# A change to a kernel

A Trainium2 kernel in raw Bass. Each change is traced through the code before it is run; then its result is given, and at the end why.

## The inputs

From the reference program:

~~~python
D_MODEL = 2048
BATCH = 1
SEQ = 512
DEPTH = 1
DEC_BATCH = 8
DEC_SEQ = 1
PAST_LEN = 4096
PAGE_SIZE = 128
N_GROUPS = 4
G_WIDTH = D_MODEL // N_GROUPS
A_CONV = 3
RET_HEADS = 4
RET_DK = G_WIDTH // RET_HEADS
RET_DV = G_WIDTH // RET_HEADS
RET_CHUNK = 128
ROPE_BASE = 10000.0
RWKV_HEAD = 64
RWKV_HEADS = G_WIDTH // RWKV_HEAD
W_LORA = 64
A_LORA = 64
G_LORA = 128
SHIFT_W = 3 * G_WIDTH + W_LORA + A_LORA + G_LORA
RWKV_GN_EPS = 64e-5
D_CONV = 31
N_MEM = 256
XA_HEADS = 4
XA_HD = D_MODEL // XA_HEADS
D_FF = 4 * D_MODEL
A_COLS = 3 * G_WIDTH
B_COLS = 4 * G_WIDTH
C_COLS = SHIFT_W
D_COLS = 2 * G_WIDTH
P_IN = A_COLS + B_COLS + C_COLS + D_COLS
EPS = 1e-6
kernel_name = 'hybrid_parallel_groups_decoder_step'
~~~

The reference program's inputs, by name, type and shape:

~~~text
x_prompt: float32 [1, 512, 2048]
x_sample: float32 [8, 1, 2048]
mem_prompt: float32 [1, 256, 2048]
state_conv_a: float32 [1, 8, 2, 512]
state_ret: float32 [1, 8, 4, 128, 128]
state_shift: float32 [1, 8, 1792]
state_wkv: float32 [1, 8, 8, 64, 64]
state_conv_d: float32 [1, 8, 30, 512]
cache_mem_k: float32 [1, 8, 256, 4, 512]
cache_mem_v: float32 [1, 8, 256, 4, 512]
g_mix: float32 [1, 2048]
w_in: float32 [1, 2048, 6400]
conv_a_w: float32 [1, 3, 512]
mu_c: float32 [1, 1792]
w0: float32 [1, 512]
w2: float32 [1, 64, 512]
a0: float32 [1, 512]
a2: float32 [1, 64, 512]
g2: float32 [1, 128, 512]
k_k: float32 [1, 512]
k_a: float32 [1, 512]
r_k: float32 [1, 512]
lnx_g: float32 [1, 512]
lnx_b: float32 [1, 512]
conv_d_w: float32 [1, 31, 512]
conv_d_b: float32 [1, 512]
ln_d_g: float32 [1, 512]
ln_d_b: float32 [1, 512]
w_out: float32 [1, 2048, 2048]
g_xa: float32 [1, 2048]
g_mem: float32 [1, 2048]
wq_x: float32 [1, 2048, 2048]
wk_x: float32 [1, 2048, 2048]
wv_x: float32 [1, 2048, 2048]
wo_x: float32 [1, 2048, 2048]
g_mlp: float32 [1, 2048]
w_up: float32 [1, 2048, 8192]
w_down: float32 [1, 8192, 2048]
g_final: float32 [2048]
~~~

## The kernel

This version passes the check below. Parts that the changes do not touch are left out, as marked.

~~~python
from contextlib import ExitStack
import numpy as np
import concourse.bass as bass
from concourse import mybir
F32 = mybir.dt.float32
F32R = mybir.dt.float32r
ACT = mybir.ActivationFunctionType
ALU = mybir.AluOpType
AX = mybir.AxisListType.X
P = 128
DM = 2048
KT = DM // P
NP = 512
NS = 8
T = NP + NS
H2 = T // 2
NM = 256
G = 512
GT = G // P
UK = 8
RING = 4
NA_T, NB_T, NC_T, ND_T = 12, 16, 14, 8
IN_T = NA_T + NB_T + NC_T + ND_T
C0, B0, D0, A0 = 0, NC_T, NC_T + NB_T, NC_T + NB_T + ND_T
FB = 8
FT = 4 * DM // P // FB
U_KV = 0
U_IN = U_KV + 2 * 2 * KT
U_OUT = U_IN + 2 * IN_T
U_Q = U_OUT + 2 * KT
U_O = U_Q + 2 * KT
U_MLP = U_O + 2 * KT
UNITS = U_MLP + FB * (2 * FT + KT)
CH = 64
LEVELS = 6
RC = 128
# ... lines 37 to 46 left out
PRM_W = _col
def constants():
# ... lines 49 to 54 left out
    blk = np.zeros((P, P), f)
# ... lines 56 to 90 left out
CST = {}
_col = 0
for _n, _a in constants().items():
    CST[_n] = (_col, _a.shape[1])
    _col += _a.shape[1]
CST_W = _col
W_COLS = 38400
# ... lines 98 to 101 left out
OFF_STG = OFF_SQ + 2 * T
OFF_MISC = OFF_STG + 2 * T
# ... lines 104 to 106 left out
class Lane:
    def __init__(self, eng, sem):
        self.eng, self.sem, self.n, self.base = eng, sem, 0, 0
    def done(self, ins):
        self.n += 1
        ins.then_inc(self.sem, 1)
        self.eng.wait_ge(self.sem, self.base + self.n)
    def tell(self, ins, sem, value):
        ins.then_inc(sem, 1)
        self.eng.wait_ge(sem, value)
def program(nc, A, O):
    ctx = ExitStack()
    with ctx:
        sems = {}
        def S(name):
            if name not in sems:
                sems[name] = ctx.enter_context(nc.semaphore(name))
            return sems[name]
        def at(kind, name):
            parts = ("mem", "x", "o", "m", "f") if kind in ("sq", "acc") else ("mem", "x", "y", "o", "a", "m")
            return parts.index(name) * (KT + (kind == "acc"))
        def sb(name, shape, dt=F32):
            return ctx.enter_context(nc.sbuf_tensor(name, shape, dt))
        raw = sb("raw", [P, RING, UK * P])
        hi = sb("hi", [P, RING, UK * P], F32R)
        lo = sb("lo", [P, RING, UK * P], F32R)
        prm = sb("prm", [P, PRM_W])
        ident, ones, swap, blk, eye2 = (sb(n, [P, CST[n][1]]) for n in ("ident", "ones", "swap", "blk", "eye2"))
        m_lt, m_le, m_lv, notfirst, epst = (sb(n, [P, CST[n][1]]) for n in ("m_lt", "m_le", "m_lv", "notfirst", "eps"))
        with nc.sbuf_tensor("work", [P, W_COLS], F32) as work:
            pass
# ... lines 138 to 145 stand in the diff
        def wk(off, *dims):
            n = int(np.prod(dims))
            v = work[:, off:off + n]
            if len(dims) == 2:
                v = v.rearrange("p (a b) -> p a b", a=dims[0])
            if len(dims) == 3:
                v = v.rearrange("p (a b c) -> p a b c", a=dims[0], b=dims[1])
            if len(dims) == 4:
                v = v.rearrange("p (a b c d) -> p a b c d", a=dims[0], b=dims[1], c=dims[2])
            return v
        def pr(name, j):
# ... lines 157 to 162 stand in the diff
        stg = wk(OFF_STG, 2, T)
        Y = wk(OFF_Y, KT, T)
        def halves(ap):
            return ap.rearrange("p (h t) -> p h t", h=2)
        def tile(ap, n):
            if isinstance(n, int):
                return ap[:, n, :]
            return ap[:, bass.ds(n, 1), :].rearrange("p a t -> p (a t)")
        def gphalf(par):
            return gp[:, par, :, 0:H2]
        raw_landed = [S(f"raw_landed{s}") for s in range(RING)]
        hi_ready, lo_ready, unit_done, evac = S("hi_ready"), S("lo_ready"), S("unit_done"), S("evac")
        two_halves = ((0, H2), (H2, T))
        def norm_pe(pe, tag, lhsT, src, sqt, joint):
            pe.wait_ge(S(tag + "_src"), 1)
            mean, var = (0, "_mean", src), (2, "_var", sqt)
            steps = [(j, *x) for x in (mean, var) for j in range(GT)] if joint else [(j, *x) for j in range(GT) for x in (mean, var)]
            for j, bank, sem, m in steps:
                if bank == 0 and not joint and j:
                    pe.wait_ge(S(tag + "_xc"), j)
                if bank == 2:
                    pe.wait_ge(S(tag + "_sq"), j + 1)
                    if not joint and j:
                        pe.wait_ge(S(tag + "_std"), j)
                for h, (c0, c1) in enumerate(two_halves):
                    last = nc.tensor.matmul(mp[:, bank + h, 0:H2], lhsT[:, :], m[:, j, c0:c1],
# ... lines 189 to 191 left out
        def norm_act(act, tag, src, sqt, n, eps, joint):
            for j in range(GT):
                act.wait_ge(S(tag + "_xc"), j + 1)
                nc.scalar.activation(sqt[:, j, :], src[:, j, :], ACT.Square).then_inc(S(tag + "_sq"), 1)
                if not joint:
                    act.wait_ge(S(tag + "_var"), j + 1)
                    nc.scalar.activation(halves(sqt[:, j, :]), mp[:, 2:4, 0:H2], ACT.Sqrt, scale=1.0 / n,
                                         bias=epst[:, eps:eps + 1]).then_inc(S(tag + "_std"), 1)
            if joint:
                act.wait_ge(S(tag + "_var"), 1)
                nc.scalar.activation(halves(sqt[:, 0, :]), mp[:, 2:4, 0:H2], ACT.Sqrt, scale=1.0 / n,
                                     bias=epst[:, eps:eps + 1]).then_inc(S(tag + "_std"), 1)
        def norm_dve(dve, lane, tag, src, sqt, n, joint):
            for j in range(GT):
                dve.wait_ge(S(tag + "_mean"), 1 if joint else j + 1)
                nc.vector.scalar_tensor_tensor(out=halves(src[:, j, :]), in0=mp[:, 0:2, 0:H2], scalar=-1.0 / n,
                                               in1=halves(src[:, j, :]), op0=ALU.mult, op1=ALU.add).then_inc(S(tag + "_xc"), 1)
# ... lines 209 to 227 left out
        def d_act(act, lane):
            act.dma_start(d_in, pt[:, D0:D0 + ND_T, :]).then_inc(S("d_loaded"), 16)
            for j in range(GT):
                act.dma_start(d_us[:, j, :, 0:TAPS - 1], A["st_d"][:, j, :, :]).then_inc(S("d_loaded"), 16)
# ... lines 232 to 234 left out
            act.dma_start(O["conv_d_p"], d_up[:, :, NP:NP + TAPS - 1]).then_inc(S("mix_stored"), 16)
            for j in range(GT):
                act.dma_start(O["conv_d_s"][:, j, :, :], d_us[:, j, :, 1:TAPS]).then_inc(S("mix_stored"), 16)
# ... lines 238 to 240 left out
        def d_dve(dve, lane):
# ... lines 242 to 249 left out
            for k in range(TAPS):
                for j in range(GT):
                    x, c = d_up[:, j, k:k + NP], d_c[:, j, 0:NP]
                    w = prm[:, w0 + j * TAPS + k:w0 + j * TAPS + k + 1]
                    if k == 0:
                        ins = nc.vector.tensor_scalar(c, x, w, pr("conv_d_b", j), ALU.mult, ALU.add)
                    else:
                        dve.wait_ge(lane.sem, first + (k - 1) * GT + j + 1)
                        ins = nc.vector.scalar_tensor_tensor(out=c, in0=x, scalar=w, in1=c, op0=ALU.mult, op1=ALU.add)
                    ins.then_inc(lane.sem, 1)
                    lane.n += 1
            for j in range(GT):
                w = prm[:, w0 + j * TAPS:w0 + (j + 1) * TAPS]
                for b in range(NS):
                    ins = nc.vector.tensor_tensor(d_w[:, j, b, :], d_us[:, j, b, :], w, ALU.mult)
                    ins.then_inc(lane.sem, 1)
# ... lines 266 to 268 left out
            for j in range(GT):
                ins = nc.vector.tensor_scalar(d_c[:, j, NP:], d_c[:, j, NP:], pr("conv_d_b", j), None, ALU.add)
# ... lines 271 to 274 left out
            for j in range(GT):
                ins = nc.vector.tensor_scalar(d_c[:, j, :], d_c[:, j, :], pr("ln_d_g", j), pr("ln_d_b", j), ALU.mult, ALU.add)
# ... lines 277 to 284 left out
        def a_act(act, lane):
            act.dma_start(a_in, pt[:, A0:A0 + NA_T, :]).then_inc(S("a_loaded"), 16)
            act.dma_start(a_us[:, :, 0:2, :], A["st_a"]).then_inc(S("a_loaded"), 16)
            act.wait_ge(S("a_u"), 3)
            act.dma_start(O["conv_a_p"], a_up[:, :, NP:NP + 2]).then_inc(S("mix_stored"), 16)
            act.dma_start(O["conv_a_s"], a_us[:, :, 1:3, :]).then_inc(S("mix_stored"), 16)
# ... lines 291 to 323 left out
        def b_act(act, lane):
# ... lines 325 to 328 left out
            for n, t in (("cos", b_cos), ("sin", b_sin), ("dmat", wk(9360, 512)), ("qdec", wk(9872, 512)),
                         ("kdec", wk(10384, 512)), ("sel", wk(10896, 1024))):
                c, w = CST[n]
                act.dma_start(t, A["consts"][:, c:c + w]).then_inc(S("b_loaded"), 16)
            act.wait_ge(S("b_rotated"), 1)
            act.dma_start(b_st, A["st_ret"]).then_inc(S("b_st_loaded"), 16)
            act.wait_ge(S("b_st_loaded"), 16)
            for h in range(GT):
                nc.scalar.activation(b_st[:, :, h, :], b_st[:, :, h, :], ACT.Copy, scale=gam[h]).then_inc(S("b_st_dec"), 1)
            act.wait_ge(S("b_s_final"), 1)
            act.dma_start(O["ret_p"], b_s).then_inc(S("mix_stored"), 16)
            act.wait_ge(S("b_st_new"), NS * GT)
            act.dma_start(O["ret_s"], b_st).then_inc(S("mix_stored"), 16)
# ... lines 342 to 401 left out
        def b_dve(dve, lane):
            dve.wait_ge(S("b_loaded"), 16 * 7)
            for j in range(2 * GT):
                dve.wait_ge(S("b_swapped"), j + 1)
                nc.vector.tensor_tensor(halves(b_rot[:, j, :]), mp[:, (j % 2) * 2:(j % 2) * 2 + 2, 0:H2], halves(b_sin), ALU.mult).then_inc(S("b_sw"), 1)
# ... lines 407 to 412 left out
            for c in range(nchunk):
                cs = slice(c * RC, (c + 1) * RC)
                ins = nc.vector.tensor_tensor(b_qd[:, :, cs], b_q[:, :, cs], b_qdec, ALU.mult)
# ... lines 416 to 426 left out
            for c in range(nchunk):
                dve.wait_ge(S("b_kv"), c + 1)
                for h in range(GT):
                    if c == 0:
                        ins = nc.vector.tensor_copy(b_s[:, h, :], mp[:, 2, h * P:(h + 1) * P])
                    else:
                        ins = nc.vector.scalar_tensor_tensor(out=b_s[:, h, :], in0=b_s[:, h, :], scalar=gam[h] ** RC,
# ... lines 434 to 442 left out
            for b in range(NS):
                dve.wait_ge(S("b_vb"), b + 1)
                for h in range(GT):
                    nc.vector.scalar_tensor_tensor(out=b_st[:, b, h, :], in0=mp[:, 2 + b % 2, h * P:(h + 1) * P],
                                                   scalar=b_k[:, h, NP + b:NP + b + 1], in1=b_st[:, b, h, :],
                                                   op0=ALU.mult, op1=ALU.add).then_inc(S("b_st_new"), 1)
# ... lines 449 to 612 left out
        def c_dve(dve, lane):
# ... lines 614 to 670 left out
            for i in range(0, NP // CH):
                ts = bass.ds(i * CH, CH)
                dve.wait_ge(S("c_g"), i * 3 + 3)
                for x, a, g in ((x_kk, c_kk, g_ex), (x_b, c_a, g_iv), (x_k, c_k, g_iv), (x_v, c_v, None)):
                    for h in range(2):
                        ps, cs_ = slice(64 * h, 64 * h + 64), slice(CH * h, CH * h + CH)
                        if g is None:
                            ins = V.tensor_copy(x[ps, :, cs_], a[ps, :, ts])
                        else:
                            ins = V.tensor_tensor(x[ps, :, cs_], a[ps, :, ts], g[ps, :, :], ALU.mult)
                        ins.then_inc(S("c_x"), 1)
# ... lines 682 to 695 left out
                V.tensor_tensor(x_Al, x_A, over(m_lv[:, 0:P], GT, P), ALU.mult).then_inc(S("c_A0"), 1)
                dve.wait_ge(S("c_A0"), i + 1)
                V.tensor_tensor(x_MT, eye4, x_Al, ALU.subtract).then_inc(S("c_M"), 1)
# ... lines 699 to 702 left out
                V.tensor_tensor(x_M, eye4, bank(0, GT, P), ALU.subtract).then_inc(S("c_M"), 1)
                per = 2 * LEVELS - 1
                dve.wait_ge(S("c_M"), i * per + 1)
                for l in range(1, LEVELS):
                    V.tensor_tensor(x_Al, x_A, over(m_lv[:, l * P:(l + 1) * P], GT, P), ALU.mult).then_inc(S("c_Al"), 1)
                    dve.wait_ge(S("c_M"), i * per + 2 * l)
                    if l < LEVELS - 1:
                        dve.wait_ge(S("c_Z"), i * (per - 2) + (2 * l))
                        V.tensor_tensor(x_M, x_M, bank(1, GT, P), ALU.subtract).then_inc(S("c_M"), 1)
                    else:
                        dve.wait_ge(S("c_Z"), i * (per - 2) + (2 * l - 1))
                    V.tensor_tensor(x_MT, x_MT, bank(2, GT, P), ALU.subtract).then_inc(S("c_M"), 1)
# ... lines 715 to 717 left out
                for p in range(GT):
                    V.scalar_tensor_tensor(out=x_F[:, p, :], in0=ident[:, :], scalar=g_in[:, p, CH - 1:CH], in1=mp[:, 2, p * P:(p + 1) * P],
                                           op0=ALU.mult, op1=ALU.subtract).then_inc(S("c_Fc"), 1)
                dve.wait_ge(S("c_R"), i + 1)
                V.tensor_tensor(r_e, r_d, bank(0, GT, CH), ALU.subtract).then_inc(S("c_Re"), 1)
# ... lines 723 to 726 left out
                V.tensor_tensor(c_S, bank(2, GT, P), x_H, ALU.add).then_inc(S("c_state"), 1)
# ... lines 728 to 743 left out
        def act_mix(act, lane):
            act.wait_ge(S("stored0"), 16 * (2 * KT + IN_T) // 2 + 16)
            act.wait_ge(S("stored1"), 16 * (2 * KT + IN_T) // 2 + 16)
# ... lines 747 to 775 left out
        def act_attn(act, lane):
            act.wait_ge(unit_done, U_O)
            act.wait_ge(evac, 2 * KT + IN_T + 2 * KT + 2)
            act.dma_start(v_t, O["mem_v"]).then_inc(S("kv_loaded"), 16)
            act.dma_start(k_t, O["mem_k"]).then_inc(S("kv_loaded"), 16)
            for h in range(4):
                act.wait_ge(S("t_bias"), h + 1)
                for t in range(NP // P):
                    nc.scalar.activation(p_r[:, t, :], mp[:, t // 2, (t % 2) * NM:(t % 2 + 1) * NM], ACT.Exp, scale=XA_SCALE,
                                         bias=p_m[:, 1, t:t + 1], accum_out=p_m[:, 2, t:t + 1]).then_inc(S("t_exp"), 1)
            act.wait_ge(S("v_nat"), 8)
            for n in range(2 * NS):
                if n >= 2:
                    act.wait_ge(S("cache_used"), n - 1)
                act.dma_start(s_kv[n % 2], A["cache_k" if n < NS else "cache_v"][n % NS]).then_inc(S(f"cache_loaded{n % 2}"), 16)
# ... lines 791 to 794 left out
        def pe_attn(pe):
# ... lines 796 to 804 left out
            pe.wait_ge(evac, 2 * KT + IN_T + 2 * KT + 2)
# ... lines 806 to 856 left out
        def dve_attn(dve, lane):
# ... lines 858 to 876 left out
            lane.done(V.tensor_reduce(s_m[0:32, 0:1], mp[0:32, 2, 0:NM], AX, ALU.max))
            lane.tell(V.tensor_scalar(s_m[0:32, 1:2], s_m[0:32, 0:1], -XA_SCALE, None, ALU.mult), S("s_bias"), 1)
            dve.wait_ge(S("s_exp"), 1)
            lane.done(V.reciprocal(s_m[0:32, 2:3], s_m[0:32, 2:3]))
# ... lines 881 to 888 left out
        def _(sp):
            def load(w, n, u, s):
                sp.wait_ge(hi_ready, u - (RING - 1))
                sp.wait_ge(lo_ready, u - (RING - 1))
                sp.dma_start(raw[:, s, :], w[bass.ds(n, 1)].rearrange("a p n -> (a p) n")).then_inc(raw_landed[s], 16)
            for s in range(RING):
                sp.dma_start(raw[:, s, :], A["w_k"][s]).then_inc(raw_landed[s], 16)
            for name, u0, first in (("w_k", U_KV, 1), ("w_v", U_KV + 2 * KT, 0), ("w_in", U_IN, 0), ("w_out", U_OUT, 0),
                                    ("w_q", U_Q, 0), ("w_o", U_O, 0)):
                for i in range(first, A[name].shape[0] // RING):
                    for s in range(RING):
                        load(A[name], i * RING + s, i * RING + (u0 + s), s)
            for f in range(0, FB):
                u = f * (2 * FT + KT)
                for i in range(0, 2 * FT // RING):
                    for s in range(RING):
                        load(A["w_up"], f * (2 * FT) + i * RING + s, u + i * RING + (U_MLP + s), s)
                for i in range(0, KT // RING):
                    for s in range(RING):
                        load(A["w_down"], f * KT + i * RING + s, u + i * RING + (U_MLP + 2 * FT + s), s)
        @block.gpsimd
        def _(pool):
            for i in range(0, UNITS // RING):
                for s in range(RING):
                    pool.wait_ge(hi_ready, i * RING + (s + 1))
# ... lines 914 to 978 stand in the diff
            lane = Lane(act, S("act_lane"))
            def split(i, ubase, s):
                act.wait_ge(raw_landed[s], i * 16 + 16 * (ubase // RING + 1))
                if not (isinstance(i, int) and ubase + RING * i < RING):
                    act.wait_ge(unit_done, i * RING + (ubase + s - (RING - 1)))
                nc.scalar.activation(hi[:, s, :], raw[:, s, :], ACT.Copy).then_inc(hi_ready, 1)
            def squares_and_hi(name, src, n, g, do_sq=True):
                for k in range(KT):
                    if k >= 2 and do_sq:
                        act.wait_ge(S("acc"), k + at("acc", name))
                    if do_sq:
# ... lines 990 to 1015 stand in the diff
                        split(i, u0 + RING, 2 * s)
# ... lines 1017 to 1069 stand in the diff
                        for q in range(2):
                            split(f * (per // RING) + (j + 1), U_MLP, 2 * s + q)
                        act.wait_ge(evac, f * (FT + KT) + (t0 + 2 * j + s + 3))
                        act.wait_ge(S("ul"), f * FT + (2 * j + s + 1))
                        nc.scalar.activation(usq[:, s, :], hid[:, s, :], ACT.Square).then_inc(S("usq"), 1)
                        act.wait_ge(S("usq"), f * FT + (2 * j + s + 1))
                        nc.scalar.activation(uh[:, 2 * j + s, :], usq[:, s, :], ACT.Copy).then_inc(S("uh"), 1)
                for j in range(KT // 4):
                    if peel and j == KT // 4 - 1:
# ... lines 1079 to 1097 stand in the diff
        def _(dve):
            lane = Lane(dve, S("dve_lane"))
            nc.vector.memset(stg[:, 0, 0:1], 0.0).then_inc(evac, 2)
            nc.vector.memset(stg[:, 0, 1:2], 0.0).then_inc(S("stored0"), 16)
            nc.vector.memset(stg[:, 1, 0:1], 0.0).then_inc(S("stored1"), 16)
# ... lines 1103 to 1109 stand in the diff
                nc.vector.tensor_tensor(acc[:, 0:n], acc[:, 0:n], sq[:, k % 2, 0:n], ALU.add).then_inc(S("acc"), 1)
            def lows(name, src, n, g, do_sq=True):
                if do_sq:
                    nc.vector.memset(acc[:, 0:n], 0.0).then_inc(S("acc"), 1)
                for k in range(KT):
                    dve.wait_ge(S("xh"), (k + 1) + at("xh", name))
                    if g:
                        nc.vector.scalar_tensor_tensor(out=xl[:, k, 0:n], in0=src(k), scalar=pr(g, k), in1=xh[:, k, 0:n].bitcast(F32),
                                                       op0=ALU.mult, op1=ALU.subtract).then_inc(S("xl"), 1)
                    else:
# ... lines 1120 to 1176 stand in the diff
            per = 2 * FT + KT
            nc.vector.memset(stg[:, 0, 0:1], 0.0).then_inc(S("ul"), 2)
            dve.wait_ge(S("ul"), 2)
            for f in range(0, FB):
                for j in range(FT // 2):
                    for s in range(2):
                        n = 2 * j + s
                        dve.wait_ge(unit_done, f * per + (U_MLP + 4 * j + 2 * s + 2))
                        nc.vector.scalar_tensor_tensor(out=halves(hid[:, s, :]), in0=gphalf(s), scalar=0.0, in1=halves(rstd[:, :]),
# ... lines 1186 to 1201 stand in the diff
_COLS = {"A": (0, 1536), "B": (1536, 3584), "C": (3584, 5376), "D": (5376, 6400)}
def _tiles(a):
    a = np.asarray(a)
    a = a.reshape(a.shape[:-1] + (a.shape[-1] // P, P))
    return np.moveaxis(np.moveaxis(a, -1, 0), -1, 1)
def _untile(a):
    a = np.moveaxis(np.moveaxis(a, 1, -1), 0, -1)
    return a.reshape(a.shape[:-2] + (-1,))
def _units(w, k_tiles):
    k, n = w.shape
    u = w.reshape(k_tiles // UK, UK, P, n // P, P).transpose(3, 0, 2, 1, 4)
    return u.reshape(-1, P, UK * P)
def _layout(i):
    c = np.ascontiguousarray
    w_in = np.concatenate([i["w_in"][0][:, _COLS[g][0]:_COLS[g][1]] for g in "CBDA"], 1)
    prm = {n: i[n][0] for n in ("g_mix", "g_xa", "g_mem", "g_mlp", "mu_c", "w0", "a0", "k_k", "k_a", "r_k", "lnx_g",
                                "lnx_b", "conv_a_w", "conv_d_b", "ln_d_g", "ln_d_b")}
    prm = {n: _tiles(a).reshape(P, -1) if a.ndim == 1 else a.reshape(-1, GT, P).transpose(2, 0, 1).reshape(P, -1)
           for n, a in prm.items()}
    prm["g_final"] = _tiles(i["g_final"])
    prm["conv_d_w"] = i["conv_d_w"][0].reshape(TAPS, GT, P).transpose(2, 1, 0).reshape(P, -1)
    x = np.concatenate([i["x_prompt"][0], i["x_sample"][:, 0]], 0)
    return {
        "w_k": c(_units(i["wk_x"][0], KT)), "w_v": c(_units(i["wv_x"][0], KT)), "w_in": c(_units(w_in, KT)),
        "w_out": c(_units(i["w_out"][0], KT)), "w_q": c(_units(i["wq_x"][0], KT)), "w_o": c(_units(i["wo_x"][0], KT)),
        "w_up": c(_units(i["w_up"][0], KT)),
        "w_down": np.concatenate([_units(i["w_down"][0][f * FT * P:(f + 1) * FT * P], FT) for f in range(FB)], 0),
        "params": c(np.concatenate([prm[n] for n in PRM], 1)),
        "consts": np.concatenate(list(constants().values()), 1),
        "x_t": c(_tiles(x)),
        "mem_t": c(_tiles(i["mem_prompt"][0])),
# ... lines 1233 to 1239 left out
        "cache_k": c(i["cache_mem_k"][0].reshape(NS, NM, KT, P).transpose(0, 3, 2, 1).reshape(NS, P, -1)),
# ... lines 1241 to 1256 left out
    y = _untile(o["y_t"])
# ... lines 1258 to 1270 left out
~~~

## The check

Each version is built for the chip and then run in the instruction-level simulator with its race detector on. The run must end, and the outputs must be finite and agree with the reference within bounds. A version can fail by a data race, a semaphore race, a deadlock, NaN or inf, wrong values, a read of memory that it has not written, or a refusal by the build. The simulator fills memory that was never written with NaN and refuses most reads of bytes that still belong to an earlier tile. The race detector takes semaphore waits and drains, with what follows from them, as order. Queue order serves between TensorE's matmuls and transposes, except in the row-tile case below; on another engine it does not order a compute instruction's write after an earlier compute instruction's read, whatever the distance. It also counts as data races, when nothing orders them, two engines on one PSUM bank and 32-partition quadrant, reads included; two matmuls from different row tiles of one tiling mode into one bank and quadrant; and two Pool instructions in which different Q7 cores both read or both write the same 16 partitions, the cores being counted from each operand's start partition. A wait on an engine's compute instruction covers its earlier compute instructions. Most reads of SBUF or PSUM bytes last written under another tensor's name are refused, padding included.

## Change 1, to the kernel above

~~~diff
--- before.py
+++ after.py
@@ -138,8 +138,11 @@
         xh = sb("xh", [P, KT, T], F32R)
         xl = sb("xl", [P, KT, T], F32R)
         sb("between", [P, OFF_Y - 2 * KT * T])
-        uh = sb("uh", [P, FT, T], F32R)
-        ul = sb("ul", [P, FT, T], F32R)
+        with nc.sbuf_tensor("uh", [P, FT, T], F32R) as uh, nc.sbuf_tensor("ul", [P, FT, T], F32R) as ul:
+            pass
+        mh = sb("mh", [P, KT, NM], F32R)
+        ml = sb("ml", [P, KT, NM], F32R)
+        sb("after", [P, 2 * FT * T - 2 * KT * NM])
         gp = ctx.enter_context(nc.psum_tensor("gp", [P, 2, 2, 512], F32))
         mp = ctx.enter_context(nc.psum_tensor("mp", [P, 4, 512], F32))
         pt = nc.dram_tensor("proj_scratch", [P, IN_T, T], F32, kind="Internal").ap()
@@ -157,6 +160,8 @@
             c = PRM[name][0] + j
             return prm[:, c:c + 1]
         X = wk(OFF_X, KT, T)
+        Mm = wk(0, KT, NM)
+        rstdx = wk(OFF_MISC, T)
         acc = wk(OFF_ACC, T)
         rstd = wk(OFF_RSTD, T)
         sq = wk(OFF_SQ, 2, T)
@@ -914,65 +919,70 @@
                     nc.gpsimd.tensor_tensor(lo[:, s, :], raw[:, s, :], hi[:, s, :].bitcast(F32), ALU.subtract).then_inc(lo_ready, 1)
         @block.tensor
         def _(pe):
-            def product(t, par, units, u, moving, cols, split=None):
+            def product(t, par, units, u, moving, cols, ready=None, base=0):
                 pe.wait_ge(evac, t + 1)
                 last_unit = len(units) - 1
                 for q, (s, k0) in enumerate(units):
                     pe.wait_ge(lo_ready, u + (q + 1))
-                    if split and q == 1:
-                        pe.wait_ge(S("xl"), split)
                     for kt in range(UK):
+                        if ready is not None:
+                            pe.wait_ge(ready, base + k0 + kt + 1)
                         wh = hi[:, s, kt * P:(kt + 1) * P]
                         wl = lo[:, s, kt * P:(kt + 1) * P]
-                        mh, ml = moving(k0 + kt)
-                        for w, m, a, b in ((wh, mh, kt == 0 and q == 0, False), (wh, ml, False, False),
-                                           (wl, mh, False, kt == UK - 1 and q == last_unit)):
+                        xhi, xlo = moving(k0 + kt)
+                        for w, m, a, b in ((wh, xhi, kt == 0 and q == 0, False), (wh, xlo, False, False),
+                                           (wl, xhi, False, kt == UK - 1 and q == last_unit)):
                             for h, (c0, c1) in enumerate(cols):
                                 last = nc.tensor.matmul(gp[:, par, h, 0:c1 - c0], w, m[:, c0:c1], start=a, stop=b)
                     last.then_inc(unit_done, 1)
             def x_moving(k):
                 return xh[:, k, :], xl[:, k, :]
+            def m_moving(k):
+                return mh[:, k, :], ml[:, k, :]
             def u_moving(k):
                 return uh[:, k, :], ul[:, k, :]
             two = ((0, H2), (H2, T))
-            def gemm(name, tiles, t0, u0, cols=two):
-                split = at("xl", name) + KT
-                pe.wait_ge(S("xl"), split - KT + UK)
-                for i in range(0, tiles // 2):
-                    for s in range(2):
-                        product(i * 2 + (t0 + s), s, ((2 * s, 0), (2 * s + 1, UK)), i * 4 + (u0 + 2 * s), x_moving, cols, split)
+            def gemm_tile(name, n, t0, u0, moving=x_moving, cols=two):
+                product(n + t0, n % 2, ((2 * (n % 2), 0), (2 * (n % 2) + 1, UK)), 2 * n + u0, moving, cols,
+                        S("xl") if n == 0 else None, at("xl", name))
             def sum_squares(name, n, cols):
                 pe.wait_ge(S("acc"), n + at("acc", name))
                 for h, (c0, c1) in enumerate(cols):
                     last = nc.tensor.matmul(mp[:, h, 0:c1 - c0], ones[:, :], acc[:, c0:c1], start=True, stop=True)
                 return last
             mem = ((0, NM),)
-            pe.wait_ge(S("const_loaded"), 16 * 11)
-            sum_squares("mem", KT + 1, mem).then_inc(S("ss"), 1)
-            gemm("mem", 2 * KT, 0, U_KV, mem)
-            sum_squares("x", KT + 1, two).then_inc(S("ss"), 1)
-            gemm("x", IN_T, 2 * KT, U_IN)
+            pe.wait_ge(S("norm_consts"), 48)
+            for n in range(2 * KT):
+                gemm_tile("mem", n, 0, U_KV, m_moving, mem)
+                if n == 1:
+                    sum_squares("mem", KT + 1, mem).then_inc(S("ss"), 1)
+                if n == KT + 4:
+                    sum_squares("x", KT + 1, two).then_inc(S("ss"), 1)
+            pe.wait_ge(S("const_loaded"), 16 * 8)
+            for n in range(IN_T):
+                gemm_tile("x", n, 2 * KT, U_IN)
             pe_mix(pe)
             t0 = 2 * KT + IN_T
-            gemm("y", KT, t0, U_OUT)
-            sum_squares("o", KT + 1, two).then_inc(S("ss"), 1)
-            gemm("o", KT, t0 + KT, U_Q)
+            for n in range(KT):
+                gemm_tile("y", n, t0, U_OUT)
+            for n in range(KT):
+                gemm_tile("o", n, t0 + KT, U_Q)
+                if n == 0:
+                    sum_squares("o", KT + 1, two).then_inc(S("ss"), 1)
             pe_attn(pe)
-            gemm("a", KT, t0 + 2 * KT, U_O)
-            sum_squares("m", KT + 1, two).then_inc(S("ss"), 1)
-            pe.wait_ge(S("xl"), KT + at("xl", "m"))
+            for n in range(KT):
+                gemm_tile("a", n, t0 + 2 * KT, U_O)
             t0 += 3 * KT
             for f in range(0, FB):
-                for j in range(FT // 2):
-                    for s in range(2):
-                        product(f * (FT + KT) + (t0 + 2 * j + s), s, ((2 * s, 0), (2 * s + 1, UK)),
-                                f * (2 * FT + KT) + (U_MLP + 4 * j + 2 * s), x_moving, two)
-                for j in range(0, KT // 4):
-                    for s in range(4):
-                        if s == 0:
-                            pe.wait_ge(S("ul"), f * FT + (FT + 2))
-                        product(f * (FT + KT) + j * 4 + (t0 + FT + s), s % 2, ((s, 0),),
-                                f * (2 * FT + KT) + j * 4 + (U_MLP + 2 * FT + s), u_moving, two)
+                for n in range(FT):
+                    s = n % 2
+                    product(f * (FT + KT) + (t0 + n), s, ((2 * s, 0), (2 * s + 1, UK)), f * (2 * FT + KT) + (U_MLP + 2 * n),
+                            x_moving, two, S("xl") if f == 0 and n == 0 else None, at("xl", "m"))
+                    if f == 0 and n == 0:
+                        sum_squares("m", KT + 1, two).then_inc(S("ss"), 1)
+                for n in range(KT):
+                    product(f * (FT + KT) + (t0 + FT + n), n % 2, ((n % 4, 0),), f * (2 * FT + KT) + (U_MLP + 2 * FT + n),
+                            u_moving, two, S("ul") if n == 0 else None, f * FT + 2)
             sum_squares("f", KT + 1, two).then_inc(S("ss"), 1)
         @block.scalar
         def _(act):
@@ -990,26 +1000,38 @@
                         nc.scalar.activation(sq[:, k % 2, 0:n], src(k), ACT.Square).then_inc(S("sq"), 1)
                     sc = pr(g, k) if g else 1.0
                     nc.scalar.activation(xh[:, k, 0:n], src(k), ACT.Copy, scale=sc).then_inc(S("xh"), 1)
-            def root(k, n, mean, cols):
+            def root(k, n, mean, cols, to):
                 act.wait_ge(S("ss"), k)
                 for h, (c0, c1) in enumerate(cols):
-                    ins = nc.scalar.activation(rstd[:, c0:c1], mp[:, h, 0:c1 - c0], ACT.Sqrt, scale=1.0 / mean, bias=epst[:, 0:1])
+                    ins = nc.scalar.activation(to[:, c0:c1], mp[:, h, 0:c1 - c0], ACT.Sqrt, scale=1.0 / mean, bias=epst[:, 0:1])
                     if h < len(cols) - 1:
                         lane.done(ins)
                 lane.tell(ins, S("root"), k)
             two = ((0, H2), (H2, T))
-            for n, t in (("ident", ident), ("ones", ones), ("swap", swap), ("blk", blk), ("eye2", eye2), ("m_lt", m_lt),
-                         ("m_le", m_le), ("m_lv", m_lv), ("notfirst", notfirst), ("eps", epst)):
+            for n, t in (("ones", ones), ("eps", epst)):
+                c, w = CST[n]
+                act.dma_start(t[:, :], A["consts"][:, c:c + w]).then_inc(S("norm_consts"), 16)
+            act.dma_start(prm[:, :], A["params"]).then_inc(S("norm_consts"), 16)
+            for c in range(4):
+                act.dma_start(Mm[:, 4 * c:4 * c + 4, :], A["mem_t"][:, 4 * c:4 * c + 4, :]).then_inc(S(f"mem_loaded{c}"), 16)
+            for n, t in (("ident", ident), ("swap", swap), ("blk", blk), ("eye2", eye2), ("m_lt", m_lt),
+                         ("m_le", m_le), ("m_lv", m_lv), ("notfirst", notfirst)):
                 c, w = CST[n]
                 act.dma_start(t[:, :], A["consts"][:, c:c + w]).then_inc(S("const_loaded"), 16)
-            act.dma_start(prm[:, :], A["params"]).then_inc(S("const_loaded"), 16)
-            act.dma_start(X[:, :, 0:NM], A["mem_t"]).then_inc(S("mem_loaded"), 16)
-            act.wait_ge(S("const_loaded"), 16 * 11)
-            act.wait_ge(S("mem_loaded"), 16)
-            squares_and_hi("mem", lambda k: X[:, k, 0:NM], NM, "g_mem")
-            for s in range(RING):
-                split(0, 0, s)
-            root(1, NM, DM, ((0, NM),))
+            for c in range(4):
+                act.dma_start(X[:, 4 * c:4 * c + 4, :], A["x_t"][:, 4 * c:4 * c + 4, :]).then_inc(S(f"x_loaded{c}"), 16)
+            act.wait_ge(S("norm_consts"), 48)
+            for k in range(KT):
+                if k % 4 == 0:
+                    act.wait_ge(S(f"mem_loaded{k // 4}"), 16)
+                nc.scalar.activation(mh[:, k, :], Mm[:, k, :], ACT.Copy, scale=pr("g_mem", k)).then_inc(S("xh"), 1)
+                if k % 4 == 1:
+                    split(0, 0, k // 4)
+            for k in range(KT):
+                if k >= 2:
+                    act.wait_ge(S("acc"), k + at("acc", "mem"))
+                nc.scalar.activation(sq[:, k % 2, 0:NM], Mm[:, k, :], ACT.Square).then_inc(S("sq"), 1)
+            root(1, NM, DM, ((0, NM),), rstd)
             def store_loop(tiles, t0, u0, dst, n, sem):
                 for i in range(0, tiles // 2):
                     for s in range(2):
@@ -1017,53 +1039,61 @@
                         split(i, u0 + RING, 2 * s + 1)
                         act.wait_ge(evac, i * 2 + (t0 + s + 3))
                         act.dma_start(dst(i * 2 + s), stg[:, s, 0:n]).then_inc(S(f"{sem}{s}"), 16)
-            store_loop(KT, 0, U_KV, lambda n: O["mem_k"][:, bass.ds(n, 1), :].rearrange("p a t -> p (a t)"), NM, "stored")
-            for i in range(0, KT // 2):
-                for s in range(2):
-                    split(i, U_KV + 2 * KT + RING, 2 * s)
-                    split(i, U_KV + 2 * KT + RING, 2 * s + 1)
-                    act.wait_ge(evac, i * 2 + (KT + s + 3))
-                    act.dma_start(O["mem_v"][:, bass.ds(i * 2 + s, 1), :].rearrange("p a t -> p (a t)"),
-                                  stg[:, s, 0:NM]).then_inc(S(f"stored{s}"), 16)
-            act.wait_ge(unit_done, U_IN)
-            act.wait_ge(S("xl"), KT + at("xl", "mem"))
-            act.dma_start(X, A["x_t"]).then_inc(S("x_loaded"), 16)
-            act.wait_ge(S("x_loaded"), 16)
-            squares_and_hi("x", lambda k: X[:, k, :], T, "g_mix")
-            root(2, T, DM, two)
+            for n in range(2 * KT):
+                split(n // 2, U_KV + RING, 2 * (n % 2))
+                split(n // 2, U_KV + RING, 2 * (n % 2) + 1)
+                if n == KT + 6:
+                    root(2, T, DM, two, rstdx)
+                act.wait_ge(evac, n + 3)
+                act.dma_start(O["mem_k" if n < KT else "mem_v"][:, n % KT, :], stg[:, n % 2, 0:NM]).then_inc(S(f"stored{n % 2}"), 16)
+                if n < KT:
+                    if n == 0:
+                        act.wait_ge(S("xl"), KT)
+                    if n % 4 == 0:
+                        act.wait_ge(S(f"x_loaded{n // 4}"), 16)
+                    nc.scalar.activation(xh[:, n, :], X[:, n, :], ACT.Copy, scale=pr("g_mix", n)).then_inc(S("xh"), 1)
+                    if n >= 2:
+                        act.wait_ge(S("acc"), n + at("acc", "x"))
+                    nc.scalar.activation(sq[:, n % 2, :], X[:, n, :], ACT.Square).then_inc(S("sq"), 1)
             store_loop(IN_T, 2 * KT, U_IN, lambda n: pt[:, bass.ds(n, 1), :].rearrange("p a t -> p (a t)"), T, "stored")
             act_mix(act, lane)
-            act.dma_start(X, A["x_t"]).then_inc(S("x_loaded"), 16)
+            act.dma_start(X, A["x_t"]).then_inc(S("x_again"), 16)
             squares_and_hi("y", lambda k: Y[:, k, :], T, None, do_sq=False)
-            def residual_loop(tiles, t0, u0, name):
-                for i in range(0, tiles // 2):
-                    for s in range(2):
-                        split(i, u0 + RING, 2 * s)
-                        split(i, u0 + RING, 2 * s + 1)
-                        act.wait_ge(evac, i * 2 + (t0 + s + 3))
-                        act.wait_ge(S("acc"), (i * 2 + (s + 1)) + at("acc", name))
-                        nc.scalar.activation(sq[:, s, :], tile(X, i * 2 + s), ACT.Square).then_inc(S("sq"), 1)
+            def hi_of_x(k, g):
+                nc.scalar.activation(xh[:, k, :], X[:, k, :], ACT.Copy, scale=pr(g, k)).then_inc(S("xh"), 1)
+            def residual(t0, u0, name, g, after):
+                for n in range(KT):
+                    split(n // 2, u0 + RING, 2 * (n % 2))
+                    split(n // 2, u0 + RING, 2 * (n % 2) + 1)
+                    if n == KT - 1:
+                        act.wait_ge(unit_done, after)
+                        hi_of_x(0, g)
+                        hi_of_x(1, g)
+                    act.wait_ge(evac, n + (t0 + 3))
+                    act.wait_ge(S("acc"), n + 1 + at("acc", name))
+                    nc.scalar.activation(sq[:, n % 2, :], X[:, n, :], ACT.Square).then_inc(S("sq"), 1)
+                for k in range(2, KT):
+                    hi_of_x(k, g)
             t0 = 2 * KT + IN_T
-            residual_loop(KT, t0, U_OUT, "o")
-            def rescale(name):
-                act.wait_ge(S("acc"), (KT + 1) + at("acc", name[0]))
-                act.wait_ge(unit_done, name[2])
-                for k in range(KT):
-                    nc.scalar.activation(xh[:, k, :], X[:, k, :], ACT.Copy, scale=pr(name[1], k)).then_inc(S("xh"), 1)
-                root(name[3], T, DM, two)
-            rescale(("o", "g_xa", U_Q, 3))
+            residual(t0, U_OUT, "o", "g_xa", U_Q)
+            root(3, T, DM, two, rstd)
             for i in range(0, KT // 2):
                 for s in range(RING):
                     split(i, U_Q + RING, s)
             act_attn(act, lane)
             act.wait_ge(S("attn_done"), 1)
             squares_and_hi("a", lambda k: Y[:, k, :], T, None, do_sq=False)
-            residual_loop(KT, t0 + 2 * KT, U_O, "m")
-            rescale(("m", "g_mlp", U_MLP, 4))
+            residual(t0 + 2 * KT, U_O, "m", "g_mlp", U_MLP)
+            root(4, T, DM, two, rstd)
             t0 += 3 * KT
             hid = wk(OFF_MISC, 2, T)
             usq = wk(OFF_SQ, 2, T)
             per = 2 * FT + KT
+            def final_square(k):
+                act.wait_ge(evac, t0 + (FB - 1) * (FT + KT) + FT + k + 3)
+                if k >= 2:
+                    act.wait_ge(S("acc"), k + at("acc", "f"))
+                nc.scalar.activation(sq[:, k % 2, :], X[:, k, :], ACT.Square).then_inc(S("sq"), 1)
             def mlp_block(f, peel):
                 for j in range(FT // 2):
                     for s in range(2):
@@ -1079,19 +1109,18 @@
                         break
                     for s in range(RING):
                         split(f * (per // RING) + (FT // 2 + j + 1), U_MLP, s)
+                        if peel:
+                            final_square(4 * j + s)
             for f in range(0, FB - 1):
                 mlp_block(f, False)
             mlp_block(FB - 1, True)
-            for k in range(KT):
-                if k == 0:
-                    act.wait_ge(evac, t0 + FB * (FT + KT) + 2)
-                if k >= 2:
-                    act.wait_ge(S("acc"), k + at("acc", "f"))
-                nc.scalar.activation(sq[:, k % 2, :], X[:, k, :], ACT.Square).then_inc(S("sq"), 1)
-            root(5, T, DM, two)
-            act.wait_ge(S("y_final"), KT)
-            act.dma_start(O["y_t"], X).then_inc(S("y_stored"), 16)
-            act.wait_ge(S("y_stored"), 16)
+            for k in range(KT - RING, KT):
+                final_square(k)
+            root(5, T, DM, two, rstd)
+            for c in range(4):
+                act.wait_ge(S("y_final"), 4 * c + 4)
+                act.dma_start(O["y_t"][:, 4 * c:4 * c + 4, :], X[:, 4 * c:4 * c + 4, :]).then_inc(S("y_stored"), 16)
+            act.wait_ge(S("y_stored"), 64)
             act.wait_ge(S("stored0"), 16 * (2 * KT + IN_T) // 2 + 16)
             act.wait_ge(S("stored1"), 16 * (2 * KT + IN_T) // 2 + 16)
         @block.vector
@@ -1103,7 +1132,7 @@
             dve.wait_ge(evac, 2)
             dve.wait_ge(S("stored0"), 16)
             dve.wait_ge(S("stored1"), 16)
-            dve.wait_ge(S("const_loaded"), 16 * 11)
+            dve.wait_ge(S("norm_consts"), 48)
             def accumulate(name, k, n):
                 dve.wait_ge(S("sq"), (k + 1) + at("sq", name))
                 dve.wait_ge(S("acc"), (k + 1) + at("acc", name))
@@ -1120,57 +1149,68 @@
                         nc.vector.tensor_tensor(xl[:, k, 0:n], src(k), xh[:, k, 0:n].bitcast(F32), ALU.subtract).then_inc(S("xl"), 1)
                     if do_sq:
                         accumulate(name, k, n)
-            def invert(k, n):
+            def invert(k, n, r):
                 dve.wait_ge(S("root"), k)
-                lane.done(nc.vector.reciprocal(rstd[:, 0:n], rstd[:, 0:n]))
-            def stage_loop(tiles, t0, u0, n):
-                for i in range(0, tiles // 2):
-                    for s in range(2):
-                        dve.wait_ge(unit_done, i * 4 + (u0 + 2 * s + 2))
-                        dve.wait_ge(S(f"stored{s}"), i * 16 + (16 * t0 // 2 + 16))
-                        if n == NM:
-                            nc.vector.tensor_tensor(stg[:, s, 0:n], gp[:, s, 0, 0:n], rstd[:, 0:n], ALU.mult).then_inc(evac, 1)
-                        else:
-                            nc.vector.tensor_tensor(halves(stg[:, s, :]), gphalf(s), halves(rstd[:, :]), ALU.mult).then_inc(evac, 1)
-            dve.wait_ge(S("mem_loaded"), 16)
-            lows("mem", lambda k: X[:, k, 0:NM], NM, "g_mem")
-            invert(1, NM)
-            stage_loop(2 * KT, 0, U_KV, NM)
-            dve.wait_ge(S("x_loaded"), 16)
-            lows("x", lambda k: X[:, k, :], T, "g_mix")
-            invert(2, T)
-            stage_loop(IN_T, 2 * KT, U_IN, T)
+                lane.done(nc.vector.reciprocal(r[:, 0:n], r[:, 0:n]))
+            def stage_tile(n, t0, u0, cols, scale):
+                s = n % 2
+                dve.wait_ge(unit_done, 2 * n + u0 + 2)
+                dve.wait_ge(S(f"stored{s}"), 16 * ((n + t0) // 2 + 1))
+                if cols == NM:
+                    nc.vector.tensor_tensor(stg[:, s, 0:NM], gp[:, s, 0, 0:NM], scale[:, 0:NM], ALU.mult).then_inc(evac, 1)
+                else:
+                    nc.vector.tensor_tensor(halves(stg[:, s, :]), gphalf(s), halves(scale[:, :]), ALU.mult).then_inc(evac, 1)
+            nc.vector.memset(acc[:, 0:NM], 0.0).then_inc(S("acc"), 1)
+            for k in range(KT):
+                dve.wait_ge(S("xh"), k + 1)
+                nc.vector.scalar_tensor_tensor(out=ml[:, k, :], in0=Mm[:, k, :], scalar=pr("g_mem", k), in1=mh[:, k, :].bitcast(F32),
+                                               op0=ALU.mult, op1=ALU.subtract).then_inc(S("xl"), 1)
+            for k in range(KT):
+                accumulate("mem", k, NM)
+            invert(1, NM, rstd)
+            nc.vector.memset(acc[:, :], 0.0).then_inc(S("acc"), 1)
+            for n in range(2 * KT):
+                if n == KT + 6:
+                    invert(2, T, rstdx)
+                stage_tile(n, 0, U_KV, NM, rstd)
+                if n < KT:
+                    dve.wait_ge(S("xh"), n + 1 + at("xh", "x"))
+                    nc.vector.scalar_tensor_tensor(out=xl[:, n, :], in0=X[:, n, :], scalar=pr("g_mix", n), in1=xh[:, n, :].bitcast(F32),
+                                                   op0=ALU.mult, op1=ALU.subtract).then_inc(S("xl"), 1)
+                    accumulate("x", n, T)
+            dve.wait_ge(S("const_loaded"), 16 * 8)
+            for n in range(IN_T):
+                stage_tile(n, 2 * KT, U_IN, T, rstdx)
             dve_mix(dve, lane)
             lows("y", lambda k: Y[:, k, :], T, None, do_sq=False)
-            dve.wait_ge(S("x_loaded"), 32)
-            def residual_loop(tiles, t0, u0, name):
+            dve.wait_ge(S("x_again"), 16)
+            def low_of_x(name, k, g):
+                dve.wait_ge(S("xh"), (k + 1) + at("xh", name))
+                nc.vector.scalar_tensor_tensor(out=xl[:, k, :], in0=X[:, k, :], scalar=pr(g, k), in1=xh[:, k, :].bitcast(F32),
+                                               op0=ALU.mult, op1=ALU.subtract).then_inc(S("xl"), 1)
+            def residual(u0, name, g):
                 nc.vector.memset(acc[:, :], 0.0).then_inc(S("acc"), 1)
-                for i in range(0, tiles // 2):
-                    for s in range(2):
-                        dve.wait_ge(unit_done, i * 4 + (u0 + 2 * s + 2))
-                        x = halves(tile(X, i * 2 + s))
-                        nc.vector.tensor_tensor(x, gphalf(s), x, ALU.add).then_inc(evac, 1)
-                        dve.wait_ge(S("sq"), (i * 2 + (s + 1)) + at("sq", name))
-                        dve.wait_ge(S("acc"), (i * 2 + (s + 1)) + at("acc", name))
-                        nc.vector.tensor_tensor(acc[:, :], acc[:, :], sq[:, s, :], ALU.add).then_inc(S("acc"), 1)
-            def lows_of_x(name, g):
-                for k in range(KT):
-                    dve.wait_ge(S("xh"), (k + 1) + at("xh", name))
-                    nc.vector.scalar_tensor_tensor(out=xl[:, k, :], in0=X[:, k, :], scalar=pr(g, k), in1=xh[:, k, :].bitcast(F32),
-                                                   op0=ALU.mult, op1=ALU.subtract).then_inc(S("xl"), 1)
+                for n in range(KT):
+                    dve.wait_ge(unit_done, 2 * n + (u0 + 2))
+                    x = halves(X[:, n, :])
+                    nc.vector.tensor_tensor(x, gphalf(n % 2), x, ALU.add).then_inc(evac, 1)
+                    if n == KT - 1:
+                        low_of_x(name, 0, g)
+                        low_of_x(name, 1, g)
+                    accumulate(name, n, T)
+                for k in range(2, KT):
+                    low_of_x(name, k, g)
             t0 = 2 * KT + IN_T
-            residual_loop(KT, t0, U_OUT, "o")
-            lows_of_x("o", "g_xa")
-            invert(3, T)
+            residual(U_OUT, "o", "g_xa")
+            invert(3, T, rstd)
             for i in range(0, KT // 2):
                 for s in range(2):
                     dve.wait_ge(unit_done, i * 4 + (U_Q + 2 * s + 2))
                     nc.vector.tensor_tensor(halves(tile(Y, i * 2 + s)), gphalf(s), halves(rstd[:, :]), ALU.mult).then_inc(evac, 1)
             dve_attn(dve, lane)
             lows("a", lambda k: Y[:, k, :], T, None, do_sq=False)
-            residual_loop(KT, t0 + 2 * KT, U_O, "m")
-            lows_of_x("m", "g_mlp")
-            invert(4, T)
+            residual(U_O, "m", "g_mlp")
+            invert(4, T, rstd)
             t0 += 3 * KT
             hid = wk(OFF_MISC, 2, T)
             usq = wk(OFF_SQ, 2, T)
@@ -1186,16 +1226,16 @@
                                                        op0=ALU.max, op1=ALU.mult).then_inc(evac, 1)
                         dve.wait_ge(S("uh"), f * FT + (n + 1))
                         nc.vector.tensor_tensor(ul[:, n, :], usq[:, s, :], uh[:, n, :].bitcast(F32), ALU.subtract).then_inc(S("ul"), 1)
-                for j in range(0, KT // 4):
-                    for s in range(4):
-                        dve.wait_ge(unit_done, f * per + j * 4 + (U_MLP + 2 * FT + s + 1))
-                        x = halves(tile(X, j * 4 + s))
-                        nc.vector.tensor_tensor(x, gphalf(s % 2), x, ALU.add).then_inc(evac, 1)
-            dve.wait_ge(evac, t0 + FB * (FT + KT) + 2)
-            nc.vector.memset(acc[:, :], 0.0).then_inc(S("acc"), 1)
-            for k in range(KT):
-                accumulate("f", k, T)
-            invert(5, T)
+                if f == FB - 1:
+                    nc.vector.memset(acc[:, :], 0.0).then_inc(S("acc"), 1)
+                for n in range(KT):
+                    dve.wait_ge(unit_done, f * per + n + (U_MLP + 2 * FT + 1))
+                    x = halves(X[:, n, :])
+                    nc.vector.tensor_tensor(x, gphalf(n % 2), x, ALU.add).then_inc(evac, 1)
+                    if f == FB - 1 and n:
+                        accumulate("f", n - 1, T)
+            accumulate("f", KT - 1, T)
+            invert(5, T, rstd)
             for k in range(KT):
                 nc.vector.scalar_tensor_tensor(out=X[:, k, :], in0=X[:, k, :], scalar=pr("g_final", k), in1=rstd[:, :],
                                                op0=ALU.mult, op1=ALU.mult).then_inc(S("y_final"), 1)
~~~

### Trace

1. Hunks in order.
   - Allocation: `uh`/`ul` are released, `mh`/`ml`/`after` take the same bytes. New views are `Mm` (work columns 0..4095) and `rstdx` (OFF_MISC, T).
   - PE: `product` gains per-k waits. `gemm_tile` replaces `gemm`. The `mem`, `x`, `o` and `m` calls of `sum_squares` move in among the product tiles. `const_loaded` becomes 128 and `norm_consts` is 48.
   - ACT: split constant loads, four-part loads of mem and x, x's hi and squares inside the K/V loop, `root(..., to)`, `x_again`, early `hi_of_x`, and `final_square` inside the last block.
   - DVE: matching `ml`, `stage_tile`, `low_of_x`, `residual`, and final accumulates inside the last down loop.

2. Space. T=520, KT*T=8320, FT=8. `uh`+`ul` is 2*8*520=8320 columns. `mh`+`ml` is 2*16*256=8192, and `after` is 8320-8192=128. The total is unchanged. `Mm` ends at column 4096, inside `xh` (0..8319) and clear of `xl` (8320..16639). `X`, `acc` and `sq` are live beside `xh`, `xl`, `uh` and `ul` in the MLP, so they overlap neither `Mm` nor `mh`; `stg` (columns 27040..28079) is clear of both too. `hid` takes 2T at OFF_MISC, so T columns for `rstdx` fit.

3. Start. DVE, PE and ACT wait `norm_consts` 48, three DMAs in full, covering ones, eps and prm. The other eight give 128, waited by PE and DVE before the w_in tiles. ACT no longer waits on them. Could ACT read `ident` or a mask too early in the mix? ACT's store of the first w_in tile waits on an evac that DVE issues after its `const_loaded` wait, so the order follows.

4. Mem normalisation. ACT writes `mh` k, xh=k+1. DVE writes `ml` k, xl=k+1. PE tile 0 waits xl 1..16 one by one, and lo_ready 1 and 2 come from splits at k=1 and 5. Tile 1 uses slots 2,3, split at k=9 and 13. Its evac wait is 2, met by the memset. PE then waits acc 17: memset 1 plus 16 accumulates. ACT square k waits acc k, which accumulate k-2 leaves. None of these needs tile 2, so there is no cycle. ss=1, root 1, invert, and DVE reaches stage 0.

5. Does `xh` overwrite `Mm` too soon? At n=0 ACT waits xl>=16, which closes DVE's reads of `Mm`. ACT's own square reads need more than queue order: root(1) waited ss, PE had waited acc 17, and those accumulates waited sq 16. That closes them. ACT's reads for `mh` are covered by DVE's xh waits.

6. K/V loop by hand.
   - n=0: splits of units 4,5 wait unit_done 1 and 2. evac 3 comes from stage 0, after stored0>=16. xh becomes 17 and sq 17. DVE, after its memset to acc 18, waits xh 17, makes xl 17, and accumulates with sq 17 and acc 18.
   - n=2: PE needs evac 3. ACT waits acc 19, which x accumulate 0 leaves.
   - n=15: xh=32, xl=32, acc=34.
   - stored0 for tile n is 16*(n//2+1): initial 16 plus one per earlier store of that parity.

   The acc memset follows root 1, hence PE's read of acc. The first x squares into `sq` come after PE's acc 17 wait.

7. Second sum. PE after tile 20 waits acc 17+17=34, met at n=15. It writes mp banks 0 and 1. Is ACT's root(1) read of bank 0 finished? Tile 20 waited evac 21, and DVE staged only after root 1. At n=22 ACT's splits wait unit_done 45 and 46, tile 22, which needs evac 23 (stage 20). Then root 2 runs while DVE waits at its invert before stage 22. PE can pass ss 2 on its own, so nothing waits in a ring. `rstd` keeps its mem values because root 2 goes to `rstdx`.

8. w_in. Tile 0 waits xl 17..32, all met. DVE waits unit_done 64+2n+2 and stored 16*((n+32)//2+1). ACT's last K/V split is unit 67, and `store_loop` goes on from 68. `act_mix` waits for every store, so `rstdx`, `mh` and `ml` are finished before its loads. Most mix lines are left out, so their exact use of OFF_MISC cannot be read.

9. Reload and residual "o". `x_again` 16 is one DMA, and DVE waits it. At n=15 ACT waits unit_done U_Q, so PE has finished with old xh and xl, then writes xh 0 and 1. X 0 and 1 are final by the evac wait of n=14. Does this deadlock with DVE? DVE at n=15 waits unit_done U_Q, adds, signals evac, and waits xh 49 and 50, which ACT issues before its evac wait. Then ACT squares tile 15 under acc 34+16, left by accumulate 14. DVE accumulates, and the remaining lows follow ACT's his.

   PE tile "o" 0 waits evac for stage 14, lo_ready for units split at n=14 and 15, and xl 49..64, then acc 51. Root 3 follows. gp par 0 is free, and `evac` t+1 protects it. The in-place X reads on DVE are ordered through ACT's evac wait and xh.

10. "m" repeats this with bases 80 for xh/xl, 48 for sq and 51 for acc. MLP tile 0 runs before the sum, as its units were split in the residual. DVE needs root 4 before hid, and PE gives ss 4 without needing any hid evacuation. `rstd`'s former readers are behind U_Q's evacs.

11. Down products. The wait is ul f*8+2+kt+1, ending at f*8+10. DVE starts ul at 2 and adds 8 per f. Splits for down units 0..3 come at up j=3. The ul increment follows its uh, so both operands are ready. The next f overwrites uh only after an evac of a later PE product, by which time the down reads are complete.

12. Last block. `sq` and `usq` are the same bytes. Can `final_square(0)` or `final_square(1)` overwrite usq while DVE still reads it for ul 6 or ul 7? ACT waits the evac of down add 0, a later DVE instruction than ul 7, and a wait covers earlier ones. ACT's uh reads are covered by DVE's uh wait.
    - k=0 and 1 wait only evac.
    - k=2 waits acc 70: memset 69, accumulate 0 makes 70, which DVE issues after add 1 and before add 2.
    - DVE at n=2 accumulates 1 with sq 66, already issued by ACT.
    - ACT's split at j=0,s=0 waits the first down unit only.
    - k=11 ends j=2, and 12..15 come from the tail loop. The total is acc 85=68+17.

    No missing or doubled k appears.

13. Output. DVE overwrites X after root 5, hence after all squares. Four DMAs wait y_final 4,8,12,16, and y_stored 64 is the full count. Each input chunk has its own semaphore, so no partial count can be mistaken for completion; the Trainium skill's DMA page requires the full 16 for that.

14. Weighing. The riskiest new access is `xh` over `Mm`, closed by `act.wait_ge(S("xl"), KT)` together with `act.wait_ge(S("ss"), k)`. Next is `sq` over `usq`, closed by `final_square`'s evac wait. The remaining doubt is the unseen mix code. The forecast is a clean run.

Verdict before the run: it passes the check (chance of passing: 86 in 100).

### Result

The version passed the check. It also gave the right result on a Trainium2 chip.

## Why change 1 passed

A near version deadlocked:

~~~text
DeadlockException: Deadlock detected!
simulate(): machine quiescent with 14 timeline(s) still parked — deadlock:
  Core 0: ACT waits for PE, PE waits for DVE, DVE waits for ACT.
  Core 0: ACT is stuck at I-31927 (Activation, kernel.py:994): unit_done (Sem106) is 504 and must be >= 505. PE I-28682 (Matmult, kernel.py:936) would add 1, but comes 48 instructions after I-28634, where PE is stuck; 11 more instructions would add to it.
  Core 0: PE is stuck at I-28634 (EventSemaphore, just before kernel.py:936): evac (Sem107) is 310 and must be >= 311. DVE I-34776
~~~

From that version to this one:

~~~diff
--- before.py
+++ after.py
@@ -1090,4 +1090,9 @@
             usq = wk(OFF_SQ, 2, T)
             per = 2 * FT + KT
+            def final_square(k):
+                act.wait_ge(evac, t0 + (FB - 1) * (FT + KT) + FT + k + 3)
+                if k >= 2:
+                    act.wait_ge(S("acc"), k + at("acc", "f"))
+                nc.scalar.activation(sq[:, k % 2, :], X[:, k, :], ACT.Square).then_inc(S("sq"), 1)
             def mlp_block(f, peel):
                 for j in range(FT // 2):
@@ -1105,12 +1110,11 @@
                     for s in range(RING):
                         split(f * (per // RING) + (FT // 2 + j + 1), U_MLP, s)
+                        if peel:
+                            final_square(4 * j + s)
             for f in range(0, FB - 1):
                 mlp_block(f, False)
             mlp_block(FB - 1, True)
-            for k in range(KT):
-                act.wait_ge(evac, t0 + (FB - 1) * (FT + KT) + FT + k + 3)
-                if k >= 2:
-                    act.wait_ge(S("acc"), k + at("acc", "f"))
-                nc.scalar.activation(sq[:, k % 2, :], X[:, k, :], ACT.Square).then_inc(S("sq"), 1)
+            for k in range(KT - RING, KT):
+                final_square(k)
             root(5, T, DM, two, rstd)
             for c in range(4):
~~~

The place most easily broken is the last down-projection block. There DVE's `accumulate("f", n - 1, T)` sits between residual adds, so each add after the second needs squares from ACT. ACT must not be held in ring splits that need later down units.

`if peel: final_square(4 * j + s)` keeps this right. For k up to 11, square k follows the split of unit 504+k, whose `unit_done` wait is only for 501+k, that is, down unit k. It then waits for add k's evac, 309+k. DVE reaches that add once accumulate k-2 is done, and this needs square k-2, already issued.

The near version issued all the splits first. After units 504 to 507, ACT stands at the split of unit 508, needing unit_done 505 with 504 reached. That is down unit 4, product tile 310, where PE needs evac 311, from add 2. evac is 310, so add 1 is done. The message breaks off at DVE's instruction, but it is likely in `accumulate("f", 0, T)`, waiting for sq 65. That square stood after every split in ACT's stream. The deciding rule comes from the code: each engine meets its waits in its own stream order. The message's ACT, PE, DVE cycle confirms it.

The trace in hindsight. The forecast was right. Step 12 decided it: its evac, sq and acc values recount correctly, and it placed the first split wait at down unit 0. It worked out splits only at `j=0,s=0`, never tested the split of unit 508 where the near version stopped, and step 14 ranked overwrites of `Mm` and `usq` as riskiest instead.

Step 9 is false in "lo_ready for units split at n=14 and 15": tile "o" 0 uses units 196 and 197, both split at n=14; n=15 splits 198 and 199.

Step 8 left the mix's use of OFF_MISC open because those lines are left out; the pass shows no conflict there under the check.

To carry over. When accumulation is moved in between the evacuations of a product loop, check that the engine supplying its input does so before any ring-refill split whose unit_done wait depends on the evacuations now held back. Run the counts to the first split beyond the units that can finish without that input.
